# Two-layer hybrid decoder step with HGRN and retention heads

A Trainium2 kernel in raw Bass, and a series of changes to it. Each change is traced through the code, then its result is given.

The kernel runs a two-layer decoder over 528 prompt columns and 32 sample columns, with four HGRN heads and four retention heads in each layer, followed by an output projection and a gated convolutional feed-forward block. Sync loads weights into `stage`, Scalar and Vector split them into the fp16 pairs `WH` and `WL`, and the tensor engine multiplies them into the PSUM tensor `ACC`, with `OT` and `SCR` taking its other products. While one head is projected, the `group` of Scalar and of Vector also runs the stages of the previous head, which is why the calls beside those stages use `hh - 1`. Pool performs the middle step of each layer norm and moves the recurrent states in and out through `S0`, `SN`, `SC` and `RSB`. Order between engines comes from counting semaphores, most with thresholds computed from the layer and the head, tile or job, and `drain` separates dependent instructions of one engine.

## The inputs

The reference program's inputs, by name, type and shape:

~~~text
x_prompt: float32 [1, 512, 1024]
x_sample: float32 [8, 4, 1024]
state_hgrn: float32 [2, 8, 4, 128, 128]
state_ret: float32 [2, 8, 4, 128, 128]
state_conv: float32 [2, 8, 2, 2816]
meta_tokens: float32 [16, 1024]
emb_ln_g: float32 [1024]
emb_ln_b: float32 [1024]
lb_logits: float32 [2, 512]
w_in: float32 [2, 1024, 4096]
hg_norm_g: float32 [2, 512]
rt_gn_g: float32 [2, 512]
rt_gn_b: float32 [2, 512]
w_o: float32 [2, 1024, 1024]
ln1_g: float32 [2, 1024]
ln1_b: float32 [2, 1024]
w_a: float32 [2, 1024, 2816]
w_b: float32 [2, 1024, 2816]
conv_w: float32 [2, 3, 2816]
conv_b: float32 [2, 2816]
w_down: float32 [2, 2816, 1024]
ln2_g: float32 [2, 1024]
ln2_b: float32 [2, 1024]
~~~

## The kernel

This version passes the check below. Parts that the changes do not touch are left out, as marked.

~~~python
from contextlib import ExitStack
import concourse.bass as bass
import numpy as np
from concourse import mybir
F32 = mybir.dt.float32
F16 = mybir.dt.float16
ALU = mybir.AluOpType
ACT = mybir.ActivationFunctionType
P = 128
D_MODEL = 1024
DEPTH = 2
SEQ = 512
N_META = 16
DEC_BATCH = 8
DEC_SEQ = 4
PAST_LEN = 4096
HEADS = 4
D_FF = 2816
CONV_W = 3
LN_EPS = 1e-5
LOG_F_MIN = float(np.log(1e-6))
ALPHA = (2 * DEPTH) ** 0.25
TP = N_META + SEQ
TS = DEC_BATCH * DEC_SEQ
T = TP + TS
HALF = T // 2
KT = D_MODEL // P
FT = D_FF // P
KD = FT // 2
UNIT = KT * 2 * P
UNIT_D = KD * P
W_SCALE = 64.0
INV_W = 1.0 / W_SCALE
C = 96
CHUNKS = [(t, min(C, TP - t)) for t in range(0, TP, C)]
NC = len(CHUNKS)
LEVELS = (48, 24, 12, 6)
A = 6
AT = 2
SPLIT = 3 * C
REST = T - SPLIT
CLAMP = -44.0
TT5 = 5
R5 = T - 4 * P
TAIL = TP - 4 * P
RT_COLS = [TP - P * i for i in range(TT5)]
RT_OFF = [sum(RT_COLS[:i]) for i in range(TT5)]
U_P, U_O, U_F, U_D = 16, 4, 22, 16
SLOT_UNITS = (U_P + U_O + U_F + U_D) // 2
TILES = 32 + 8 + 2 * FT + 8
ACC_TILES = TILES // 2
O_TILE, F_TILE, D_TILE = 32, 40, 40 + 2 * FT
SCR_START = (11, 6, 5)
SCR_LN = (2, 1, 1)
SCR_HG = (17, 9, 8)
SCR_RT = (13, 7, 6)
SCR_CIN = (1, 1, 0)
SCR_COUT = (6, 3, 3)
SCR_LAYER = tuple(2 * a + HEADS * (b + c) + d + e for a, b, c, d, e in zip(SCR_LN, SCR_HG, SCR_RT, SCR_CIN, SCR_COUT))
OT_LAYER = 2 + HEADS + 2 * HEADS
# ... lines 61 to 71 left out
def const_tables():
# ... lines 73 to 89 left out
    pos = np.concatenate([np.arange(TP), np.tile(PAST_LEN + np.arange(DEC_SEQ), DEC_BATCH)]).astype(np.float32)
# ... lines 91 to 123 left out
    def job(self, bank):
        free = self.bank[bank]
        self.full, self.bank[bank] = self.full + 1, free + 1
        return self.full, free
def hybrid_decoder_step(nc, x_prompt, x_sample, state_hgrn, state_ret, state_conv, meta_tokens, emb_ln_g, emb_ln_b,
# ... lines 129 to 147 left out
    SEQS = DEC_BATCH * HEADS
    with ExitStack() as ctx:
        def sb(name, shape, dt=F32):
            return ctx.enter_context(nc.sbuf_tensor(name, shape, dt))
        def sem(name):
            return ctx.enter_context(nc.semaphore(name))
        tab = sb("tab", [P, n_const])
        X = sb("X", [P, KT, T])
        XH, XL = sb("XH", [P, KT, T], F16), sb("XL", [P, KT, T], F16)
        OHL = sb("OHL", [P, 2 * KT, T], F16)
        OH, OL = OHL[:, 0:KT, :], OHL[:, KT:2 * KT, :]
        stage = sb("stage", [P, 2, UNIT])
        WH, WL = sb("WH", [P, 2, UNIT], F16), sb("WL", [P, 2, UNIT], F16)
        shared = sb("shared", [P, FT * T])
        HHL = shared[:, :].bitcast(F16).rearrange("p (k t) -> p k t", k=2 * FT)
        HH, HL = HHL[:, 0:FT, :], HHL[:, FT:2 * FT, :]
        Z = sb("Z", [P, len(LEVELS), TP])
        DK, DQ = sb("DK", [P, TP]), sb("DQ", [P, TP])
# ... lines 166 to 168 left out
        def part(width):
            at[0] += width
            return shared[:, at[0] - width:at[0]]
        KTOK, VTOK, SC = part(NC * P), part(NC * P), part(NC * P)
        KVTOK = shared[:, 0:2 * NC * P].rearrange("p (n c) -> p n c", n=2)
        S0, SN = part(DEC_BATCH * P), part(DEC_BATCH * P)
        PTR = part(RT_OFF[-1] + TAIL)
        SQ, R, TO = part(T), part(T), part(T)
        assert at[0] <= FT * T - D_FF
        CIN = shared[0:2 * DEC_BATCH, FT * T - D_FF:FT * T]
        CSO = OHL[:, :, :].rearrange("p k t -> p (k t)").bitcast(F32)[0:2 + 2 * DEC_BATCH, 0:D_FF]
        XT = shared[:, 0:TT5 * D_MODEL].rearrange("p (i d) -> p i d", i=TT5)
        S0b, SNb = (t.rearrange("p (b v) -> p b v", b=DEC_BATCH) for t in (S0, SN))
        S1, S2, SQT, MU, MSQ, VAR, RSTD, MR = B, Q, E, T1, T2, T3, QS, QD
        AX, CX = (T1, T2), (T3, Fb)
        VX = sb("VX", [TS, DEC_BATCH, P])
        KVTS = sb("KVTS", [TS, 2, P])
        PTS = sb("PTS", [C, TP])
        PTSS = sb("PTSS", [TS, TS])
        RSB = sb("RSB", [P, P])
        KVS = sb("KVS", [P, TS])
        EN = sb("EN", [P, TS])
        AS = sb("AS", [P, DEC_BATCH, CONV_W - 1 + DEC_SEQ])
        CST = sb("CST", [P, FT, 2 * DEC_BATCH])
        CSB = sb("CSB", [P, FT, 2 + 2 * DEC_BATCH])
# ... lines 194 to 198 left out
        LBT, OMLB = sb("LBT", [P, DEPTH * HEADS]), sb("OMLB", [P, DEPTH * HEADS])
        LE = sb("LE", [P, 6, HEADS])
        def table(name):
            a, w = cols[name]
            return tab[:, a:a + w]
# ... lines 204 to 207 left out
        ACC = ctx.enter_context(nc.psum_tensor("ACC", [P, 2, 2, 512], F32))
        OT = ctx.enter_context(nc.psum_tensor("OT", [P, 2, 512], F32))
        SCR = ctx.enter_context(nc.psum_tensor("SCR", [P, 2, 512], F32))
# ... lines 211 to 222 left out
        y_ready, sq_ready, sq_used, sums_ready = sem("y_ready"), sem("sq_ready"), sem("sq_used"), sem("sums_ready")
        mu_ready, var_ready, rstd_ready, mr_ready = sem("mu_ready"), sem("var_ready"), sem("rstd_ready"), sem("mr_ready")
        ln_mul, ln_sub, ln_out, x_ready = sem("ln_mul"), sem("ln_sub"), sem("ln_out"), sem("x_ready")
        f_ready, lnf_parts, f2_ready, k_ready = sem("f_ready"), sem("lnf_parts"), sem("f2_ready"), sem("k_ready")
        q_clamped, q_sig, diff_ready, exps_ready = sem("q_clamped"), sem("q_sig"), sem("diff_ready"), sem("exps_ready")
        ew_ready, v_ready, g_raw, g_clamped, g_sig, g_ready = (
            sem(n) for n in ("ew_ready", "v_ready", "g_raw", "g_clamped", "g_sig", "g_ready"))
        tok_ready, vx_ready, pts_ready, states_ready = sem("tok_ready"), sem("vx_ready"), sem("pts_ready"), sem("states_ready")
        decays_used = sem("decays_used")
        e_ready = sem("e_ready")
        sn_ready, s0_in, sn_stored, fin_stored, fin_ready = (
            sem("sn_ready"), sem("s0_in"), sem("sn_stored"), sem("fin_stored"), sem("fin_ready"))
        o_copied, oc_ready, hsq_ready, hr_ready = sem("o_copied"), sem("oc_ready"), sem("hsq_ready"), sem("hr_ready")
        to_ready, oh_ready, ol_ready = sem("to_ready"), sem("oh_ready"), sem("ol_ready")
        cin_in, cst_ready, a_ready, conv_ready, gelu_ready = (
            sem("cin_in"), sem("cst_ready"), sem("a_ready"), sem("conv_ready"), sem("gelu_ready"))
        ht_ready, hh_ready, h_ready, cso_ready, cso_stored = (
            sem("ht_ready"), sem("hh_ready"), sem("h_ready"), sem("cso_ready"), sem("cso_stored"))
        out_ready, out_stored = sem("out_ready"), sem("out_stored")
        def halves(ap):
            return ap.rearrange("p (a n) -> p a n", a=2)
        def base(l):
            return tuple(s + l * n for s, n in zip(SCR_START, SCR_LAYER))
        def scr_hg(l, p):
            return Scratch(base(l), SCR_LN, tuple(p * n for n in SCR_HG))
        def scr_rt(l, p):
            return Scratch(base(l), SCR_LN, tuple(HEADS * n for n in SCR_HG), tuple(p * n for n in SCR_RT))
        def scr_cin(l):
            return scr_rt(l, HEADS)
        def scr_ln1(l):
            return Scratch(tuple(scr_rt(l, HEADS).job(0)[:1]) + tuple(scr_rt(l, HEADS).bank), (0, 1, 0))
        def scr_cout(l):
            s = scr_ln1(l)
            return Scratch((s.full, *s.bank), SCR_LN)
        def bcast(ap, n):
            return ap.unsqueeze(2).to_broadcast([ap.shape[0], ap.shape[1], n])
        def level_halves(n, src=None):
# ... lines 260 to 264 left out
        def _(sp):
# ... lines 266 to 272 left out
            def load(s, j, halves_):
                sp.wait_ge(w_lo[s], 1 + j)
                for dst, src in halves_:
                    sp.dma_start(dst, src).then_inc(stage_full[s], 16)
            def unit(s):
                return stage[:, s, :].rearrange("p (k c) -> p k c", k=KT)
            def load_sections(s, j, l, p, sections):
                load(s, j, [(unit(s)[:, :, P * n:P * n + P], w_in_v[:, ds(l * KT, KT), ds(p * P + sec * HEADS * P, P)])
                            for n, sec in enumerate(sections)])
# ... lines 282 to 307 left out
        def _(pool):
            for n, counter in enumerate((fin_stored, sn_stored, cso_stored)):
                pool.dma_start(unread[0:1, n:n + 1], consts[0:1, 0:1]).then_inc(counter, 16)
            nc.gpsimd.memset(PTS[:, :], 0.0).then_inc(pts_zero, 1)
            def move(ready, out, src, done):
                pool.wait_ge(params_ready, 1)
                pool.wait_ge(*ready)
                pool.dma_start(out, src).then_inc(done, 16)
            def norm_middle(n):
                pool.wait_ge(mr_ready, n + 1)
                for m in range(KT):
                    pool.wait_ge(ln_mul, n * KT + m + 1)
                    nc.gpsimd.tensor_tensor(X[:, m, :], X[:, m, :], MR[:, 0:T], ALU.subtract).then_inc(ln_sub, 1)
            def head_states(l, p, kind, s0_v, sn_v, fin_v, fin_src):
                hh = l * 2 * HEADS + kind * HEADS + p
                ot_done = l * OT_LAYER + 1 + (p if kind == 0 else HEADS + 2 * p)
                move((ot_full, ot_done), S0b, s0_v[ds(l * SEQS + p, DEC_BATCH, HEADS)].rearrange("b k v -> k b v"), s0_in)
                move((fin_ready, hh + 1), fin_v[ds((l * HEADS + p) * P, P), :], fin_src, fin_stored)
                move((sn_ready, hh + 1), sn_v[ds(l * SEQS + p, DEC_BATCH, HEADS)].rearrange("b k v -> k b v"), SNb, sn_stored)
            with pool.Fori(0, DEPTH) as l:
                norm_middle(2 * l)
                move((acc_full, 1 + l * TILES), CIN, cin_v[ds(l * 2 * DEC_BATCH, 2 * DEC_BATCH), :], cin_in)
                with pool.Fori(0, HEADS) as p:
                    head_states(l, p, 0, s0_hg_v, sn_hg_v, fin_hg_v, SC[:, (NC - 1) * P:NC * P])
                with pool.Fori(0, HEADS) as p:
                    head_states(l, p, 1, s0_rt_v, sn_rt_v, fin_rt_v, RSB[:, :])
                norm_middle(2 * l + 1)
                move((cso_ready, l + 1), cp_v[ds(l * 2, 2), :], CSO[0:2, :], cso_stored)
                move((cso_ready, l + 1), cs_v[ds(l * 2 * DEC_BATCH, 2 * DEC_BATCH), :], CSO[2:18, :], cso_stored)
            norm_middle(2 * DEPTH)
            pool.wait_ge(fin_stored, 16 + 16 * DEPTH * 2 * HEADS)
            pool.wait_ge(sn_stored, 16 + 16 * DEPTH * 2 * HEADS)
            pool.wait_ge(cso_stored, 16 + 32 * DEPTH)
        @block.tensor
        def _(pe):
# ... lines 343 to 361 left out
            def norm_stats(n, ot, scr):
                pe.wait_ge(sums_ready, n + 1)
                pe.wait_ge(ot_read, 1 + ot)
                for h in range(2):
                    last = mm(OT[:, h, 0:HALF], ones_ln, S1[:, h * HALF:(h + 1) * HALF], start=True, stop=True)
# ... lines 367 to 371 left out
            def products(acc, s, width, col, wk, xh, xl, xk, n, first, final, wait_k=None, between=()):
                for k in range(n):
                    for step in between[k] if between else ():
                        step()
                    if wait_k is not None:
                        pe.wait_ge(wait_k[0], wait_k[1] + k)
                    for w, x in ((WH, xh), (WH, xl), (WL, xh)):
# ... lines 379 to 384 left out
            def gemm_tile(l, j, s, c, half_tile, xh, xl, wait_k=None, between=()):
                if c == 0:
                    pe.wait_ge(w_lo[s], 1 + j + 1)
                pe.wait_ge(acc_read[c], 1 + l * ACC_TILES + half_tile)
                products(c, s, 2 * P, c * P, lambda k: k, xh, xl, 0, KT, True, True, wait_k, between).then_inc(acc_full, 1)
            def job(scr, bank):
                _, free = scr.job(bank)
                pe.wait_ge(scr_read[bank], free)
# ... lines 393 to 578 left out
            with pe.Fori(0, DEPTH) as l:
# ... lines 580 to 601 left out
                with pe.Fori(0, KT // 2) as q:
                    for c in range(2):
                        j = l * SLOT_UNITS + 21 + 2 * q + c
                        pe.wait_ge(acc_read[c], 1 + l * ACC_TILES + D_TILE // 2 + q)
                        for s in range(2):
                            pe.wait_ge(w_lo[s], 1 + j + 1)
                            products(c, s, P, 0, lambda k: k, HH, HL, s * KD, KD, s == 0, s == 1,
                                     (h_ready, 1 + l * FT + s * KD + 1) if c == 0 else None
                                     ).then_inc(acc_full if s == 1 else half_used, 1)
            norm_stats(2 * DEPTH, DEPTH * OT_LAYER, Scratch(base(DEPTH)))
            scr = Scratch(base(DEPTH), SCR_LN)
# ... lines 613 to 622 left out
        def _(act):
# ... lines 624 to 638 left out
            def split_hi(s, j, used, width=UNIT):
                act.wait_ge(*used)
                act.wait_ge(stage_full[s], 32 * (j + 1))
                f(WH[:, s, 0:width], stage[:, s, 0:width], ACT.Copy, scale=W_SCALE).then_inc(w_hi[s], 1)
            def squares(n, m, y):
                act.wait_ge(y_ready, y)
                act.wait_ge(sq_used, 1 + n * KT + m)
                src = X[:, m, :] if isinstance(m, int) else X[:, ds(m, 1), :].rearrange("p o t -> p (o t)")
                f(SQT[:, 0:T], src, ACT.Square).then_inc(sq_ready, 1)
            def norm_apply(n, ot, last=False):
                act.wait_ge(ot_full, ot + 1)
                src = OT[:, :, 0:HALF]
                f(halves(MU[:, 0:T]), src, ACT.Copy)
                f(halves(MSQ[:, 0:T]), src, ACT.Square).then_inc(ot_read, 1)
                act.drain().then_inc(mu_ready, 1)
                act.wait_ge(var_ready, n + 1)
# ... lines 655 to 663 left out
            def sigmoid(buf, width, done):
                f(buf[:, 0:width], buf[:, 0:width], ACT.Exp, scale=-1.0)
                act.drain()
                f(buf[:, 0:width], buf[:, 0:width], ACT.Ln, bias=1.0)
                act.drain()
                f(buf[:, 0:width], buf[:, 0:width], ACT.Exp, scale=-1.0).then_inc(done, 1)
            def read_acc(buf, c, tile, done):
                act.wait_ge(acc_full, 1 + tile + 1)
                f(halves(buf[:, 0:T]), ACC[:, c, :, 0:HALF], ACT.Copy, scale=INV_W).then_inc(acc_read[c], 1)
                if done is not None:
                    act.drain().then_inc(done, 1)
            def hg_gate(l, p):
                n = l * HEADS + p
                act.wait_ge(f_ready, n + 1)
                f(T1[:, 0:T], Fb[:, 0:T], ACT.Exp, scale=-1.0)
                act.drain()
                f(T2[:, 0:T], T1[:, 0:T], ACT.Ln, bias=1.0)
                f(T3[:, 0:T], T1[:, 0:T], ACT.Ln, bias=1.0, scale=LBT[:, ds(n, 1)]).then_inc(lnf_parts, 1)
                act.wait_ge(f2_ready, n + 1)
                f(Fb[:, 0:T], Fb[:, 0:T], ACT.Exp, scale=-1.0)
                act.drain()
                f(Fb[:, 0:T], Fb[:, 0:T], ACT.Copy, scale=OMLB[:, ds(n, 1)]).then_inc(k_ready, 1)
            def hg_exponentials(l, p):
                act.wait_ge(diff_ready, l * HEADS + p + 1)
                f(T3[:, 0:T], T3[:, 0:T], ACT.Exp)
                f(EN[:, :], B[:, TP:T], ACT.Exp, scale=-1.0)
                for n in range(len(LEVELS)):
                    for z, sign in zip(level_halves(n), (-1.0, 1.0)):
                        f(z, z, ACT.Exp, scale=sign)
                f(DQ[:, :], DK[:, :], ACT.Exp)
                f(DK[:, :], DK[:, :], ACT.Exp, scale=-1.0).then_inc(exps_ready, 1)
            def hg_query(l, p):
                act.wait_ge(q_clamped, l * HEADS + p + 1)
                sigmoid(T1, T, q_sig)
                act.wait_ge(decays_used, 1 + l * 2 * HEADS + p)
                f(E[:, 0:T], B[:, 0:T], ACT.Exp).then_inc(e_ready, 1)
            def out_gate(hh):
                act.wait_ge(g_clamped, hh + 1)
                sigmoid(R, T, g_sig)
            def hg_a(l, p, scr):
                for bank, dst in ((1, KTOK), (0, VTOK)):
                    full, _ = scr.job(bank)
                    act.wait_ge(scr_full, full)
                    f(dst[0:C, 0:4 * P], SCR[0:C, bank, :], ACT.Copy).then_inc(scr_read[bank], 1)
# ... lines 708 to 715 left out
                act.wait_ge(scr_full, full)
                f(KVTS[:, :, :], SCR[0:TS, 0, 0:2 * P].rearrange("p (n v) -> p n v", n=2), ACT.Copy).then_inc(scr_read[0], 1)
                act.drain().then_inc(tok_ready, 1)
            def hg_c(l, p):
                act.wait_ge(ot_full, l * OT_LAYER + 2 + p)
# ... lines 721 to 725 left out
            eps_h = tab[:, eps_at + 5:eps_at + 6]
            def hg_d(l, p, scr):
                hh = l * 2 * HEADS + p
                act.wait_ge(g_ready, hh + 1)
                for bank, (a, b) in enumerate(((0, SPLIT), (SPLIT, T))):
                    full, _ = scr.job(bank)
                    act.wait_ge(scr_full, full)
                    f(R[:, a:b], SCR[:, bank, 0:b - a], ACT.Ln, bias=eps_h).then_inc(scr_read[bank], 1)
                act.drain()
                f(R[:, :], R[:, :], ACT.Exp, scale=-0.5).then_inc(hr_ready, 1)
                high_output(p, hh)
# ... lines 737 to 740 left out
                def d():
                    for b in (1, 0, 1, 0):
                        s.job(b)
                    hg_d(l, p, s)
                return (lambda: hg_a(l, p, s)), None, (lambda: hg_c(l, p)), None, d
            def rt_a(l, p, scr):
                k_at = cols["k_dec"][0]
                full, _ = scr.job(0)
                act.wait_ge(scr_full, full)
                for i in range(4):
                    last = f(KTOK[:, i * P:(i + 1) * P], SCR[:, 0, i * P:(i + 1) * P], ACT.Copy, scale=tab[:, ds(k_at + i * HEADS + p, 1)])
                last.then_inc(scr_read[0], 1)
                full, _ = scr.job(1)
                act.wait_ge(scr_full, full)
                f(VTOK[:, 0:4 * P], SCR[:, 1, :], ACT.Copy).then_inc(scr_read[1], 1)
                full, _ = scr.job(0)
                act.wait_ge(scr_full, full)
                f(KTOK[0:TAIL, 4 * P:5 * P], SCR[0:TAIL, 0, 0:P], ACT.Copy, scale=tab[0:TAIL, ds(k_at + 4 * HEADS + p, 1)])
                f(VTOK[0:TAIL, 4 * P:5 * P], SCR[0:TAIL, 0, P:2 * P], ACT.Copy)
                f(KVTS[:, 0, :], SCR[0:TS, 0, 2 * P:3 * P], ACT.Copy, scale=tab[0:TS, ds(cols["k_dec_s"][0] + p, 1)])
                f(KVTS[:, 1, :], SCR[0:TS, 0, 3 * P:4 * P], ACT.Copy).then_inc(scr_read[0], 1)
                act.drain().then_inc(tok_ready, 1)
                for bank in (1, 0, 1, 0, 1):
                    scr.job(bank)
            def rt_b(l, p, scr):
                hh = l * 2 * HEADS + HEADS + p
                full, _ = scr.job(0)
                act.wait_ge(fin_stored, 16 + 16 * hh)
                act.wait_ge(scr_full, full)
                f(RSB[:, :], SCR[:, 0, 0:P], ACT.Copy).then_inc(scr_read[0], 1)
                act.drain().then_inc(fin_ready, 1)
                act.wait_ge(ot_full, l * OT_LAYER + 2 + HEADS + 2 * p)
                f(SQ[:, 0:SPLIT], OT[:, 0, 0:SPLIT], ACT.Copy)
                f(SQ[:, SPLIT:T], OT[:, 1, 0:REST], ACT.Copy).then_inc(ot_read, 1)
                act.drain().then_inc(o_copied, 1)
            def rt_c(l, p):
                act.wait_ge(oc_ready, l * HEADS + p + 1)
                f(SQ[:, :], TO[:, :], ACT.Square).then_inc(hsq_ready, 1)
            def rt_d(l, p):
# ... lines 780 to 782 left out
                f(R[:, 0:SPLIT], OT[:, 0, 0:SPLIT], ACT.Ln, bias=eps_h)
                f(R[:, SPLIT:T], OT[:, 1, 0:REST], ACT.Ln, bias=eps_h).then_inc(ot_read, 1)
                act.drain()
                f(R[:, :], R[:, :], ACT.Exp, scale=-0.5).then_inc(hr_ready, 1)
# ... lines 787 to 790 left out
            def group(l, g, head, kind, stages=(None,) * 5):
# ... lines 792 to 795 left out
                if squares_ is not None:
                    out_gate(hh - 1)
                if a is not None:
                    a()
                if kind == 0:
                    hg_gate(l, head)
                if b is not None:
                    b()
                if kind == 0:
                    hg_exponentials(l, head)
                    read_acc(Q, 1, tile + 1, None)
                split_hi(0, j + 1, (acc_full, 1 + tile + 2))
                if kind == 0:
                    hg_query(l, head)
                if squares_ is not None:
                    squares_()
                if c is not None:
                    out_gate(hh - 1)
                    c()
                read_acc(V, 0, tile + 2, v_ready)
# ... lines 816 to 828 left out
            with act.Fori(0, DEPTH) as l:
# ... lines 830 to 854 left out
                nc.scalar.preload_act_table(ACT.Gelu_apprx_tanh)
                act.wait_ge(sn_stored, 16 + (l + 1) * 2 * HEADS * 16)
                act.wait_ge(fin_stored, 16 + (l + 1) * 2 * HEADS * 16)
                with act.Fori(0, FT // 2) as i:
                    n0 = l * FT + 2 * i
                    split_hi(1, l * SLOT_UNITS + 10 + i, (acc_full, 1 + l * TILES + F_TILE + 4 * i))
                    for c in range(2):
                        act.wait_ge(h_ready, 1 + n0)
                        act.wait_ge(acc_full, 1 + l * TILES + F_TILE + 4 * i + c + 1)
                        f(halves(AX[c][:, 2:2 + T]), ACC[:, c, :, 0:HALF], ACT.Copy, scale=INV_W)
                        f(halves(CX[c][:, 0:T]), ACC[:, c, :, 0:HALF], ACT.Identity, scale=CW2[:, ds(n0 + c, 1)],
                          bias=par[:, ds(l * P + CONV_W * FT + 2 * i + c, 1)]).then_inc(acc_read[c], 1)
                        act.drain().then_inc(a_ready, 1)
                    split_hi(0, l * SLOT_UNITS + 11 + i, (acc_full, 1 + l * TILES + F_TILE + 4 * i + 2))
# ... lines 869 to 913 left out
        def _(dve):
            tt, ts, stt = nc.vector.tensor_tensor, nc.vector.tensor_scalar, nc.vector.scalar_tensor_tensor
            def split_lo(s, j, width=UNIT):
                dve.wait_ge(w_hi[s], j + 1)
                stt(out=WL[:, s, 0:width], in0=stage[:, s, 0:width], scalar=W_SCALE, in1=WH[:, s, 0:width],
                    op0=ALU.mult, op1=ALU.subtract).then_inc(w_lo[s], 1)
            def row(m):
                return X[:, m, :] if isinstance(m, int) else X[:, ds(m, 1), :].rearrange("p o t -> p (o t)")
# ... lines 922 to 936 left out
            def norm_apply(n, scr, last=False):
# ... lines 938 to 948 left out
                for m in range(KT + 2):
                    if m < KT:
                        tt(X[:, m, :], X[:, m, :], RSTD[:, 0:T], ALU.mult).then_inc(ln_mul, 1)
                    if m >= 2 and not last:
                        dve.wait_ge(ln_out, n * KT + m - 1)
                        tt(XL[:, m - 2, :], X[:, m - 2, :], XH[:, m - 2, :], ALU.subtract).then_inc(x_ready, 1)
            def hg_gate(l, p, tile):
                n = l * HEADS + p
                dve.wait_ge(acc_full, 1 + tile + 1)
                ts(halves(Fb[:, 0:T]), ACC[:, 0, :, 0:HALF], INV_W, CLAMP, ALU.mult, ALU.max).then_inc(acc_read[0], 1)
                dve.drain().then_inc(f_ready, 1)
                dve.wait_ge(lnf_parts, n + 1)
                tt(Fb[:, 0:T], Fb[:, 0:T], T2[:, 0:T], ALU.add).then_inc(f2_ready, 1)
                tt(T3[:, 0:T], T3[:, 0:T], T2[:, 0:T], ALU.subtract)
                dve.drain()
                ts(T3[:, 0:T], T3[:, 0:T], LOG_F_MIN, None, ALU.max)
                dve.drain()
                nc.vector.tensor_tensor_scan(B[:, 0:T], keep, T3[:, 0:T], 0.0, ALU.mult, ALU.add)
                dve.drain()
            def hg_exponents(l, p):
                tt(T3[:, 0:TP - TP % C].rearrange("p (c t) -> p c t", t=C), bcast(B[:, C - 1:TP:C], C),
                   B[:, 0:TP - TP % C].rearrange("p (c t) -> p c t", t=C), ALU.subtract)
                tt(T3[:, TP - TP % C:TP], B[:, TP - 1:TP].to_broadcast([P, TP % C]), B[:, TP - TP % C:TP], ALU.subtract)
                tt(T3[:, TP:T].rearrange("p (b t) -> p b t", t=DEC_SEQ), bcast(B[:, TP + DEC_SEQ - 1:T:DEC_SEQ], DEC_SEQ),
                   B[:, TP:T].rearrange("p (b t) -> p b t", t=DEC_SEQ), ALU.subtract)
                for n, h in enumerate(LEVELS):
                    end = TP // (2 * h) * 2 * h
                    tt(Z[:, n, 0:end].rearrange("p (b t) -> p b t", t=2 * h), B[:, 0:end].rearrange("p (b t) -> p b t", t=2 * h),
                       bcast(B[:, h - 1:end:2 * h], 2 * h), ALU.subtract)
                tt(DK[:, :].rearrange("p (b t) -> p b t", t=A), B[:, 0:TP].rearrange("p (b t) -> p b t", t=A),
                   bcast(B[:, AT:TP:A], A), ALU.subtract).then_inc(diff_ready, 1)
            def hg_query(l, p, j, mixed, steps):
                n = l * HEADS + p
                dve.wait_ge(acc_read[1], 1 + l * ACC_TILES + 2 * p + 1)
                ts(T1[:, 0:T], Q[:, 0:T], CLAMP, None, ALU.max).then_inc(q_clamped, 1)
                dve.wait_ge(k_ready, n + 1)
                dve.wait_ge(exps_ready, n + 1)
                tt(KE[:, 0:T], Fb[:, 0:T], T3[:, 0:T], ALU.mult)
                tt(KVS[:, :], Fb[:, TP:T], EN[:, :], ALU.mult)
                for m in range(len(LEVELS)):
                    left, _ = level_halves(m)
                    tt(left, left, level_halves(m, Fb)[0], ALU.mult)
                tt(DK[:, :], DK[:, :], Fb[:, 0:TP], ALU.mult)
                dve.wait_ge(q_sig, n + 1)
                tt(Q[:, 0:T], Q[:, 0:T], T1[:, 0:T], ALU.mult)
                dve.drain()
                for m in range(len(LEVELS)):
                    _, right = level_halves(m)
                    tt(right, right, level_halves(m, Q)[1], ALU.mult)
                tt(DQ[:, :], DQ[:, :], Q[:, 0:TP], ALU.mult)
                for step in steps:
                    step()
                split_lo(0, j)
                dve.wait_ge(e_ready, n + 1)
                if mixed is not None:
                    dve.wait_ge(ot_full, mixed)
                tt(QD[:, 0:T], Q[:, 0:T], E[:, 0:T], ALU.mult)
                dve.drain().then_inc(ew_ready, 1)
            def rotate(c, dst):
                tt(halves(T1[0:64, 0:T]), ACC[64:P, c, :, 0:HALF], halves(sinT[64:P, :]), ALU.mult)
                tt(halves(T1[64:P, 0:T]), ACC[0:64, c, :, 0:HALF], halves(sinT[0:64, :]), ALU.mult)
                tt(halves(T2[:, 0:T]), ACC[:, c, :, 0:HALF], halves(cosT), ALU.mult).then_inc(acc_read[c], 1)
                dve.drain()
                tt(dst[:, 0:T], T1[:, 0:T], T2[:, 0:T], ALU.add)
            def rt_key(tile):
                dve.wait_ge(acc_full, 1 + tile + 1)
                rotate(0, KE)
            def rt_query(l, p, j, tile, mixed):
                dve.wait_ge(acc_full, 1 + tile + 1)
                split_lo(0, j)
                if mixed is not None:
                    dve.wait_ge(ot_full, mixed)
                rotate(1, QD)
                dve.drain()
                tt(QS[:, TP:T], QD[:, TP:T], tab[:, ds(cols["q_dec"][0] + p * TS, TS)], ALU.mult)
                dve.drain().then_inc(ew_ready, 1)
            def clamp_gate(hh):
                dve.wait_ge(g_raw, hh + 1)
                ts(R[:, :], G[:, 0:T], CLAMP, None, ALU.max).then_inc(g_clamped, 1)
            def out_gate(hh):
                dve.wait_ge(g_sig, hh + 1)
                tt(G[:, 0:T], G[:, 0:T], R[:, :], ALU.mult).then_inc(g_ready, 1)
                dve.drain()
            def expand_values(hh):
                dve.wait_ge(tok_ready, hh + 1)
                tt(VX[:, :, :], KVTS[:, 1:2, :].to_broadcast([TS, DEC_BATCH, P]), bcast(seqm[0:TS, :], P),
                   ALU.mult).then_inc(vx_ready, 1)
            def decay_states(hh, decayed):
                dve.wait_ge(s0_in, 16 * (hh + 1))
                dve.wait_ge(sn_stored, 16 + 16 * hh)
                decayed()
                dve.drain().then_inc(decays_used, 1)
            def add_sample_steps(scr, banks):
                for n, bank in enumerate(banks):
                    full, _ = scr.job(bank)
                    dve.wait_ge(scr_full, full)
                    w = SN[:, 512 * n:512 * (n + 1)]
                    tt(w, w, SCR[:, bank, :], ALU.add).then_inc(scr_read[bank], 1)
                dve.drain().then_inc(sn_ready, 1)
            def hg_scores(l, p, scr):
                hh = l * 2 * HEADS + p
                def keep_level(n, chunks, bank, o):
                    regular = [c for c in chunks if c[1] == C]
                    m = masks[0:C, n - 1, :].bitcast(mybir.dt.uint32)
                    t, k = regular[0][0], len(regular)
                    last = nc.vector.copy_predicated(PTS[:, t:t + k * C].rearrange("p (c t) -> p c t", t=C),
                                                     m.unsqueeze(1).to_broadcast([C, k, C]),
                                                     SCR[0:C, bank, o:o + k * C].rearrange("p (c t) -> p c t", t=C))
                    for t, w in chunks[k:]:
                        last = nc.vector.copy_predicated(PTS[0:w, t:t + w], m[0:w, 0:w], SCR[0:w, bank, o + k * C:o + k * C + w])
                    return last
                for n, (bank, first, second) in enumerate(HG_JOBS):
                    full, _ = scr.job(bank)
                    dve.wait_ge(scr_full, full)
                    if n == 0:
                        nc.vector.tensor_copy(PTS[0:C // 2, 0:TP - TP % C].rearrange("p (c t) -> p c t", t=C)[:, :, C // 2:C],
                                              SCR[0:C // 2, bank, REST_HG:REST_HG + (NC - 1) * C // 2].rearrange("p (c t) -> p c t", t=C // 2))
                    elif n == 1:
                        tt(PTSS[:, :], SCR[0:TS, bank, SPLIT:SPLIT + TS], mask32[0:TS, :], ALU.mult)
                    else:
                        nc.vector.memset(wait_spot[:, :], 0.0)
                    dve.drain()
                    last = keep_level(*first, bank, 0)
                    if n and second is not None:
                        dve.drain()
                        last = keep_level(*second, bank, REST_HG)
                    last.then_inc(scr_read[bank], 1)
                dve.drain().then_inc(pts_ready, 1)
            def hg_states(l, p, scr):
                hh = l * 2 * HEADS + p
                expand_values(hh)
                dve.wait_ge(fin_stored, 16 + 16 * hh)
                for n in range(2):
                    full, _ = scr.job(1 - n)
                    if n:
                        dve.drain()
                    dve.wait_ge(scr_full, full)
                    for c in range(4 * n, min(4 * n + 4, NC)):
                        u, s = SCR[:, 1 - n, (c - 4 * n) * P:(c - 4 * n + 1) * P], SC[:, c * P:(c + 1) * P]
                        if c == 0:
                            last = nc.vector.tensor_copy(s, u)
                        else:
                            if c > 4 * n:
                                dve.drain()
                            end = sum(CHUNKS[c])
                            last = stt(out=s, in0=SC[:, (c - 1) * P:c * P], scalar=E[:, end - 1:end], in1=u,
                                       op0=ALU.mult, op1=ALU.add)
                    last.then_inc(scr_read[1 - n], 1)
                dve.drain().then_inc(states_ready, 1)
                dve.drain().then_inc(fin_ready, 1)
                last_e = E[:, TP + DEC_SEQ - 1:T:DEC_SEQ]
                decay_states(hh, lambda: tt(SNb, S0b, bcast(last_e, P), ALU.mult))
            def low_output(row_, hh):
                dve.wait_ge(oh_ready, hh + 1)
                tt(OL[:, ds(row_, 1), :].rearrange("p o t -> p (o t)"), TO[:, :], OH[:, ds(row_, 1), :].rearrange("p o t -> p (o t)"),
                   ALU.subtract).then_inc(ol_ready, 1)
            def hg_d(l, p):
                hh = l * 2 * HEADS + p
                dve.wait_ge(hr_ready, hh + 1)
                tt(TO[:, 0:SPLIT], OT[:, 0, 0:SPLIT], R[:, 0:SPLIT], ALU.mult)
                tt(TO[:, SPLIT:T], OT[:, 1, 0:REST], R[:, SPLIT:T], ALU.mult).then_inc(ot_read, 1)
                dve.drain()
                stt(out=TO[:, :], in0=TO[:, :], scalar=par[:, ds(l * HEADS + 2 * P + ROW_HG + p, 1)], in1=G[:, 0:T],
                    op0=ALU.mult, op1=ALU.mult).then_inc(to_ready, 1)
                low_output(p, hh)
            def hg_stages(l, p):
                s = scr_hg(l, p)
                def states():
                    for b in (1, 0, 1, 0):
                        s.job(b)
                    hg_states(l, p, s)
                return (lambda: hg_scores(l, p, s)), states, None, (lambda: hg_d(l, p)), (lambda: add_sample_steps(s, (1, 0)))
            def rt_a(l, p, scr):
                hh = l * 2 * HEADS + HEADS + p
                bank = 1
                for job in RT_JOBS:
                    full, _ = scr.job(bank)
                    dve.wait_ge(scr_full, full)
                    for i, t0, t1, o in job:
                        r = P if i < 4 else TAIL
                        u, w = t0 - i * P, t1 - t0
                        last = tt(PTR[0:r, RT_OFF[i] + u:RT_OFF[i] + u + w], SCR[0:r, bank, o:o + w],
                                  tab[0:r, ds(decay_at + p * TP + u, w)], ALU.mult)
                    if job is RT_JOBS[-1]:
                        last = tt(PTSS[:, :], SCR[0:TS, bank, TAIL:TAIL + TS], tab[0:TS, ds(cols["mask_rt"][0] + p * TS, TS)], ALU.mult)
                    last.then_inc(scr_read[bank], 1)
                    bank = 1 - bank
                dve.drain().then_inc(pts_ready, 1)
                expand_values(hh)
            def rt_b(l, p, scr):
                hh = l * 2 * HEADS + HEADS + p
                scr.job(0)
                decay_states(hh, lambda: ts(SN[:, :], S0[:, :], tab[:, ds(cols["gamma4"][0] + p, 1)], None, ALU.mult))
                add_sample_steps(scr, (1, 0))
            def rt_c(l, p, scr):
                for bank, (a, b) in ((1, (0, SPLIT)), (0, (SPLIT, T))):
                    full, _ = scr.job(bank)
                    dve.wait_ge(scr_full, full)
# ... lines 1147 to 1161 left out
                    s.job(b)
                return (lambda: rt_a(l, p, s)), (lambda: rt_b(l, p, s)), (lambda: rt_c(l, p, s)), (lambda: rt_d(l, p))
            def group(l, g, head, kind, stages=(None,) * 4, mixed=None, mixed_kind=None):
                a, b, c, d, *steps = stages
                j, tile = l * SLOT_UNITS + g, l * TILES + 4 * g
                hh = l * 2 * HEADS + kind * HEADS + head
                if a is not None:
                    a()
                split_lo(1, j)
                if d is not None and c is None:
                    out_gate(hh - 1)
                if kind == 0:
                    hg_gate(l, head, tile)
                    hg_exponents(l, head)
                    if b is not None:
                        b()
                    hg_query(l, head, j + 1, mixed, steps)
                else:
                    if mixed_kind == 0:
                        dve.wait_ge(tok_ready, hh)
                    rt_key(tile)
                    if b is not None:
                        b()
                    for step in steps:
                        step()
                    rt_query(l, head, j + 1, tile + 1, mixed)
                if c is not None:
                    out_gate(hh - 1)
                    c()
                if d is not None:
                    d()
                clamp_gate(hh)
            for counter in (*w_lo, acc_full, *acc_read, ot_read, sq_used, h_ready, decays_used):
                dve.drain().then_inc(counter, 1)
            dve.wait_ge(params_ready, 1)
            lb = par[:, 2 * P + ROW_LB:2 * P + ROW_LB + 2 * HEADS].rearrange("p (l h) -> p l h", l=DEPTH)
            for l in range(DEPTH):
                ts(CW2[:, l * FT:(l + 1) * FT], par[:, l * P + 2 * FT:l * P + 3 * FT], INV_W, None, ALU.mult)
            tt(LE[:, 0, :], lb[:, 0, :], lb[:, 1, :], ALU.max)
            dve.drain()
            for l in range(DEPTH):
                last = tt(LE[:, 1 + l, :], lb[:, l, :], LE[:, 0, :], ALU.subtract)
# ... lines 1204 to 1232 left out
            with dve.Fori(0, DEPTH) as l:
# ... lines 1234 to 1252 left out
                dve.wait_ge(cst_ready, l + 1)
                dve.wait_ge(sn_stored, 16 + (l + 1) * 2 * HEADS * 16)
                dve.wait_ge(fin_stored, 16 + (l + 1) * 2 * HEADS * 16)
                for c in range(2):
                    nc.vector.memset(AX[c][:, 0:2], 0.0)
                dve.drain()
                with dve.Fori(0, FT // 2) as i:
# ... lines 1260 to 1278 left out
                    for c in range(2):
                        cx = CX[c]
                        dve.wait_ge(gelu_ready, n0 + c + 1)
                        dve.wait_ge(acc_full, 1 + l * TILES + F_TILE + 4 * i + 3 + c)
                        stt(out=halves(cx[:, 0:T]), in0=ACC[:, c, :, 0:HALF], scalar=INV_W, in1=halves(cx[:, 0:T]),
                            op0=ALU.mult, op1=ALU.mult).then_inc(acc_read[c], 1)
                        dve.drain().then_inc(ht_ready, 1)
                    for c in range(2):
                        one = lambda t: t[:, ds(2 * i + c, 1), :].rearrange("p o t -> p (o t)")
                        dve.wait_ge(hh_ready, n0 + c + 1)
                        tt(one(HL), CX[c][:, 0:T], one(HH), ALU.subtract).then_inc(h_ready, 1)
                zero_sums()
                def down(q, last):
# ... lines 1292 to 1294 left out
                            split_lo(0, l * SLOT_UNITS + 22 + 2 * q + c, UNIT_D)
                        residual(l, 2 * l + 2, 2 * q + c, c, D_TILE + 2 * q + c)
                with dve.Fori(0, KT // 2 - 1) as q:
                    down(q, False)
                down(KT // 2 - 1, True)
            norm_apply(2 * DEPTH, Scratch(base(DEPTH)), last=True)
N_PARAM_DMAS = 2 * DEPTH + 2 * (2 * DEPTH + 1) + 4
RT_JOBS = [[(0, 0, SPLIT, 0)], [(0, SPLIT, TP, 0)], [(1, P, TP, 0)],
           [(2, 2 * P, TP, 0), (3, 3 * P, TP, TP - 2 * P)], [(4, 4 * P, TP, 0)]]
HG_SLOTS = ([1, 2, 3, 4, 5, 6, 7], [8, 9, 10, 11], [13, 14], [26, 27], [23, 24, 24, 25, 25, 26], [28, 29])
HG_SLOTS_RT = ([1, 2, 3, 4, 5, 6, 7], [8, 9, 10, 11], [12, 13], [14, 15], [19, 20, 21, 22, 23, 23], [27, 28])
REST_HG = TP - SPLIT
LEFT, RIGHT = CHUNKS[:3], CHUNKS[3:]
HG_JOBS = [(0, (1, RIGHT), (0, None)), (1, (1, LEFT), None), (0, (2, LEFT), None), (1, (2, RIGHT), (3, RIGHT)),
           (0, (3, LEFT), None), (1, (4, LEFT), None), (0, (4, RIGHT), None)]
RT_SLOTS = ([3, 4, 5], [6, 7, 8, 9, 10], [11], [12, 13], [15, 16], [21, 22], [28])
_INS = ['x_prompt', 'x_sample', 'state_hgrn', 'state_ret', 'state_conv', 'meta_tokens', 'emb_ln_g', 'emb_ln_b',
        'lb_logits', 'w_in', 'hg_norm_g', 'rt_gn_g', 'rt_gn_b', 'w_o', 'ln1_g', 'ln1_b', 'w_a', 'w_b', 'conv_w',
        'conv_b', 'w_down', 'ln2_g', 'ln2_b']
_OUTS = [(1, SEQ, D_MODEL), (DEC_BATCH, DEC_SEQ, D_MODEL), (DEPTH, 1, HEADS, P, P), (DEPTH, DEC_BATCH, HEADS, P, P),
         (DEPTH, 1, HEADS, P, P), (DEPTH, DEC_BATCH, HEADS, P, P), (DEPTH, 1, CONV_W - 1, D_FF),
         (DEPTH, DEC_BATCH, CONV_W - 1, D_FF)]
def kernel(**inputs):
# ... lines 1318 to 1321 left out
    for name in _INS:
        a = np.ascontiguousarray(inputs[name])
        arrays[f"in_{name}_dram"] = a
        args.append(nc.dram_tensor(f"in_{name}_dram", a.shape, mybir.dt.from_np(a.dtype), kind="ExternalInput").ap())
    tables = const_tables()
    arrays["in_tables_dram"] = tables
    args.append(nc.dram_tensor("in_tables_dram", tables.shape, F32, kind="ExternalInput").ap())
    for i, shape in enumerate(_OUTS):
        args.append(nc.dram_tensor(f"out_{i}_dram", shape, F32, kind="ExternalOutput").ap())
# ... lines 1331 to 1334 left out
~~~

## The check

Each version is built for the chip and then run in the instruction-level simulator with its race detector on. The run must end, and the outputs must be finite and agree with the reference within bounds. A version can fail by a data race (a PSUM bank conflict among them), a semaphore race, a deadlock, NaN or inf, wrong values, a read of memory that it has not written, or a refusal by the build. The simulator fills memory that was never written with NaN and refuses most reads of bytes that still belong to an earlier tile.

## Change 1, to the kernel above

~~~diff
--- before.py
+++ after.py
@@ -229,7 +229,7 @@
             sem(n) for n in ("ew_ready", "v_ready", "g_raw", "g_clamped", "g_sig", "g_ready"))
         tok_ready, vx_ready, pts_ready, states_ready = sem("tok_ready"), sem("vx_ready"), sem("pts_ready"), sem("states_ready")
         decays_used = sem("decays_used")
-        e_ready = sem("e_ready")
+        sn_decayed, e_ready = sem("sn_decayed"), sem("e_ready")
         sn_ready, s0_in, sn_stored, fin_stored, fin_ready = (
             sem("sn_ready"), sem("s0_in"), sem("sn_stored"), sem("fin_stored"), sem("fin_ready"))
         o_copied, oc_ready, hsq_ready, hr_ready = sem("o_copied"), sem("oc_ready"), sem("hsq_ready"), sem("hr_ready")
@@ -322,6 +322,13 @@
                 hh = l * 2 * HEADS + kind * HEADS + p
                 ot_done = l * OT_LAYER + 1 + (p if kind == 0 else HEADS + 2 * p)
                 move((ot_full, ot_done), S0b, s0_v[ds(l * SEQS + p, DEC_BATCH, HEADS)].rearrange("b k v -> k b v"), s0_in)
+                pool.wait_ge(tok_ready, hh + 1)
+                nc.gpsimd.tensor_tensor(VX[:, :, :], KVTS[:, 1:2, :].to_broadcast([TS, DEC_BATCH, P]), bcast(seqm[0:TS, :], P),
+                                        ALU.mult).then_inc(vx_ready, 1)
+                if kind == 0:
+                    pool.wait_ge(s0_in, 16 * (hh + 1))
+                    pool.wait_ge(sn_stored, 16 + 16 * hh)
+                    nc.gpsimd.tensor_tensor(SNb, S0b, bcast(E[:, TP + DEC_SEQ - 1:T:DEC_SEQ], P), ALU.mult).then_inc(sn_decayed, 1)
                 move((fin_ready, hh + 1), fin_v[ds((l * HEADS + p) * P, P), :], fin_src, fin_stored)
                 move((sn_ready, hh + 1), sn_v[ds(l * SEQS + p, DEC_BATCH, HEADS)].rearrange("b k v -> k b v"), SNb, sn_stored)
             with pool.Fori(0, DEPTH) as l:
@@ -695,7 +702,8 @@
             def hg_query(l, p):
                 act.wait_ge(q_clamped, l * HEADS + p + 1)
                 sigmoid(T1, T, q_sig)
-                act.wait_ge(decays_used, 1 + l * 2 * HEADS + p)
+                act.wait_ge(decays_used, 1 + l * HEADS + p)
+                act.wait_ge(sn_decayed, 1 + l * HEADS + p)
                 f(E[:, 0:T], B[:, 0:T], ACT.Exp).then_inc(e_ready, 1)
             def out_gate(hh):
                 act.wait_ge(g_clamped, hh + 1)
@@ -1029,15 +1037,11 @@
                 dve.wait_ge(g_sig, hh + 1)
                 tt(G[:, 0:T], G[:, 0:T], R[:, :], ALU.mult).then_inc(g_ready, 1)
                 dve.drain()
-            def expand_values(hh):
-                dve.wait_ge(tok_ready, hh + 1)
-                tt(VX[:, :, :], KVTS[:, 1:2, :].to_broadcast([TS, DEC_BATCH, P]), bcast(seqm[0:TS, :], P),
-                   ALU.mult).then_inc(vx_ready, 1)
             def decay_states(hh, decayed):
                 dve.wait_ge(s0_in, 16 * (hh + 1))
                 dve.wait_ge(sn_stored, 16 + 16 * hh)
                 decayed()
-                dve.drain().then_inc(decays_used, 1)
+                dve.drain()
             def add_sample_steps(scr, banks):
                 for n, bank in enumerate(banks):
                     full, _ = scr.job(bank)
@@ -1076,7 +1080,6 @@
                 dve.drain().then_inc(pts_ready, 1)
             def hg_states(l, p, scr):
                 hh = l * 2 * HEADS + p
-                expand_values(hh)
                 dve.wait_ge(fin_stored, 16 + 16 * hh)
                 for n in range(2):
                     full, _ = scr.job(1 - n)
@@ -1095,9 +1098,11 @@
                                        op0=ALU.mult, op1=ALU.add)
                     last.then_inc(scr_read[1 - n], 1)
                 dve.drain().then_inc(states_ready, 1)
+                dve.drain().then_inc(decays_used, 1)
                 dve.drain().then_inc(fin_ready, 1)
-                last_e = E[:, TP + DEC_SEQ - 1:T:DEC_SEQ]
-                decay_states(hh, lambda: tt(SNb, S0b, bcast(last_e, P), ALU.mult))
+            def sample_states(l, p, scr):
+                dve.wait_ge(sn_decayed, 1 + l * HEADS + p + 1)
+                add_sample_steps(scr, (1, 0))
             def low_output(row_, hh):
                 dve.wait_ge(oh_ready, hh + 1)
                 tt(OL[:, ds(row_, 1), :].rearrange("p o t -> p (o t)"), TO[:, :], OH[:, ds(row_, 1), :].rearrange("p o t -> p (o t)"),
@@ -1117,7 +1122,7 @@
                     for b in (1, 0, 1, 0):
                         s.job(b)
                     hg_states(l, p, s)
-                return (lambda: hg_scores(l, p, s)), states, None, (lambda: hg_d(l, p)), (lambda: add_sample_steps(s, (1, 0)))
+                return (lambda: hg_scores(l, p, s)), states, None, (lambda: hg_d(l, p)), (lambda: sample_states(l, p, s))
             def rt_a(l, p, scr):
                 hh = l * 2 * HEADS + HEADS + p
                 bank = 1
@@ -1134,7 +1139,6 @@
                     last.then_inc(scr_read[bank], 1)
                     bank = 1 - bank
                 dve.drain().then_inc(pts_ready, 1)
-                expand_values(hh)
             def rt_b(l, p, scr):
                 hh = l * 2 * HEADS + HEADS + p
                 scr.job(0)
@@ -1168,13 +1172,13 @@
                 if a is not None:
                     a()
                 split_lo(1, j)
-                if d is not None and c is None:
-                    out_gate(hh - 1)
                 if kind == 0:
                     hg_gate(l, head, tile)
                     hg_exponents(l, head)
                     if b is not None:
                         b()
+                    if d is not None:
+                        out_gate(hh - 1)
                     hg_query(l, head, j + 1, mixed, steps)
                 else:
                     if mixed_kind == 0:
@@ -1184,6 +1188,8 @@
                         b()
                     for step in steps:
                         step()
+                    if steps:
+                        out_gate(hh - 1)
                     rt_query(l, head, j + 1, tile + 1, mixed)
                 if c is not None:
                     out_gate(hh - 1)
@@ -1191,7 +1197,7 @@
                 if d is not None:
                     d()
                 clamp_gate(hh)
-            for counter in (*w_lo, acc_full, *acc_read, ot_read, sq_used, h_ready, decays_used):
+            for counter in (*w_lo, acc_full, *acc_read, ot_read, sq_used, h_ready, decays_used, sn_decayed):
                 dve.drain().then_inc(counter, 1)
             dve.wait_ge(params_ready, 1)
             lb = par[:, 2 * P + ROW_LB:2 * P + ROW_LB + 2 * HEADS].rearrange("p (l h) -> p l h", l=DEPTH)
~~~

The change moves the `VX` expansion and the HGRN `SNb` decay from the Vector engine to Pool, adds `sn_decayed`, recounts `decays_used` per HGRN head, and moves `out_gate` later. Two things are to be checked: whether `E` is overwritten in `hg_query` only after `hg_states` and Pool have read it, and whether Pool's new waits in `head_states` can all be met without a cycle.

In `hg_query`, `E` is written by `f(E[:, 0:T], B[:, 0:T], ACT.Exp).then_inc(e_ready, 1)`. The start-up loop gives `decays_used` and `sn_decayed` 1 each. `hg_states` then adds 1 to `decays_used` on a drain behind its last read of `E`, and Pool's `SNb` multiply adds 1 to `sn_decayed` when it completes. `hg_query` waits on both for `1 + l * HEADS + p`: 1 to 4, then 5 to 8. That is 1 plus every earlier HGRN head, and retention heads add to neither, so both readers have finished.

Pool's `tok_ready` wait of `hh + 1` is met by stage `a` on Scalar, which stands ahead of the `hg_query` that needs this decay. `s0_in` at `16 * (hh + 1)` follows a load that Pool has just issued. `sn_stored` at `16 + 16 * hh` counts the start-up DMA and `hh` stores already issued. `sample_states` needs `sn_decayed`, which Pool gives before stopping at `fin_ready` and `sn_ready`. Each of these waits leads to earlier work, so they close no circle.

Verdict: it passes the check.

Result: the version passed the check.

## Change 2, on top of change 1

This one passes the check and is taken as given; a later change starts from it.

~~~diff
--- before.py
+++ after.py
@@ -810,8 +810,11 @@
                 if b is not None:
                     b()
                 if kind == 0:
+                    if d is None:
+                        read_acc(Q, 1, tile + 1, None)
                     hg_exponentials(l, head)
-                    read_acc(Q, 1, tile + 1, None)
+                    if d is not None:
+                        read_acc(Q, 1, tile + 1, None)
                 split_hi(0, j + 1, (acc_full, 1 + tile + 2))
                 if kind == 0:
                     hg_query(l, head)
@@ -1041,7 +1044,7 @@
                 dve.wait_ge(s0_in, 16 * (hh + 1))
                 dve.wait_ge(sn_stored, 16 + 16 * hh)
                 decayed()
-                dve.drain()
+                dve.drain().then_inc(decays_used, 1)
             def add_sample_steps(scr, banks):
                 for n, bank in enumerate(banks):
                     full, _ = scr.job(bank)
@@ -1307,7 +1310,7 @@
 N_PARAM_DMAS = 2 * DEPTH + 2 * (2 * DEPTH + 1) + 4
 RT_JOBS = [[(0, 0, SPLIT, 0)], [(0, SPLIT, TP, 0)], [(1, P, TP, 0)],
            [(2, 2 * P, TP, 0), (3, 3 * P, TP, TP - 2 * P)], [(4, 4 * P, TP, 0)]]
-HG_SLOTS = ([1, 2, 3, 4, 5, 6, 7], [8, 9, 10, 11], [13, 14], [26, 27], [23, 24, 24, 25, 25, 26], [28, 29])
+HG_SLOTS = ([1, 2, 3, 4, 5, 6, 7], [7, 8, 9, 10], [12, 13], [22, 22], [23, 23, 24, 24, 25, 25], [28, 28])
 HG_SLOTS_RT = ([1, 2, 3, 4, 5, 6, 7], [8, 9, 10, 11], [12, 13], [14, 15], [19, 20, 21, 22, 23, 23], [27, 28])
 REST_HG = TP - SPLIT
 LEFT, RIGHT = CHUNKS[:3], CHUNKS[3:]
~~~

## Change 3, on top of change 2

~~~diff
--- before.py
+++ after.py
@@ -1044,7 +1044,7 @@
                 dve.wait_ge(s0_in, 16 * (hh + 1))
                 dve.wait_ge(sn_stored, 16 + 16 * hh)
                 decayed()
-                dve.drain().then_inc(decays_used, 1)
+                dve.drain()
             def add_sample_steps(scr, banks):
                 for n, bank in enumerate(banks):
                     full, _ = scr.job(bank)
~~~

The change removes the `decays_used` increment from the drain in `decay_states`, so that only `hg_states` advances that semaphore after its initial increment. Two things are to be checked: whether every `decays_used` threshold in `hg_query` is reached in both layers, and whether `S0` and `SN` in `rt_b` stay ordered against the loads and stores of neighbouring heads.

The start-up loop gives `decays_used` 1, and `hg_states` adds 1 for each HGRN head. `hg_query` asks for `1 + l * HEADS + p`, which is 1 to 4 and then 5 to 8. Before that, Scalar passes `act.wait_ge(q_clamped, l * HEADS + p + 1)`. Vector gives that count from its own `hg_query`, which its queue holds behind `hg_states` of every earlier HGRN head. Those `l * HEADS + p` increments have therefore landed when Scalar arrives, and no threshold can park it in either layer.

In `rt_b`, `decay_states` waits for `s0_in` at `16 * (hh + 1)` and `sn_stored` at `16 + 16 * hh`, so this head's load and the previous head's store have completed before `SN` is written. The remaining `dve.drain()` separates that write from the additions in `add_sample_steps`, which ends by raising `sn_ready`. Pool's store waits for `sn_ready` at `hh + 1`, and the next load into `S0` stands behind that wait on Pool's queue. No line of that chain reads `decays_used`, so the order of `S0` and `SN` is unchanged.

Verdict: it passes the check.

Result: the version passed the check.

## Change 4, on top of change 1

~~~diff
--- before.py
+++ after.py
@@ -1041,7 +1041,7 @@
                 dve.wait_ge(s0_in, 16 * (hh + 1))
                 dve.wait_ge(sn_stored, 16 + 16 * hh)
                 decayed()
-                dve.drain()
+                dve.drain().then_inc(decays_used, 1)
             def add_sample_steps(scr, banks):
                 for n, bank in enumerate(banks):
                     full, _ = scr.job(bank)
~~~

The change attaches a `decays_used` increment to the drain in `decay_states`, so that retention heads advance the semaphore as well as HGRN heads. Two things are to be checked: whether every wait on `decays_used` is still reached in both layers, and whether the waits in `hg_query` on the Scalar engine hold its write of `E` until `hg_states` has finished reading the previous head's values.

In the version it starts from, `decay_states` is called only by `rt_b`, four times a layer, and `hg_states` raises `decays_used` four times a layer. With the start-up 1, the semaphore now reaches 9 after layer 0 and 17 after layer 1. `hg_query` asks for `1 + l * HEADS + p`, which is 1 to 4 and then 5 to 8. Layer 0's retention heads come after its HGRN heads, so its four waits see the same counts as without the change. The four of layer 1 meet a count already at 9. All eight are reached.

In layer 1 that wait consequently holds nothing back. Scalar's `hg_query` begins, however, with `act.wait_ge(q_clamped, l * HEADS + p + 1)`. Vector raises `q_clamped` in its own `hg_query`, behind `hg_states` of the previous HGRN head and the drains that end it. The Trainium skill, "PSUM — Partial Sum Buffer", states that VectorE's queue is strict FIFO and that a drain waits for an idle engine. Vector's reads of `E` are over by then, and Pool's are still held by `sn_decayed`, whose count is untouched.

Verdict: it passes the check.

Result: the version passed the check.
